# A change to a kernel

A Trainium2 kernel in raw Bass. Each change is traced through the code before it is run; then its result is given, and at the end why.

## The inputs

From the reference program:

~~~python
D_MODEL = 1024
BATCH = 1
SEQ = 256
DEPTH = 2
CHUNK = 64
EPS = 1e-6
ROPE_BASE = 10000.0
RET_HEADS = 4
RET_DIM = 128
RET_VDIM = 128
ATT_HEADS = 8
ATT_DIM = 64
ATT_LEFT_CHUNKS = 8
REL_CLIP = 128
REL_SIZE = CHUNK - 1 + REL_CLIP + 1
SB_HEADS = 16
SB_DIM = 64
SB_BLOCK = 128
N_EXPERTS = 16
N_GROUPS = 4
TOP_K = 2
D_EXPERT = 512
N_EVEN = (DEPTH + 1) // 2
N_ODD = DEPTH // 2
RET_W = RET_HEADS * RET_DIM
RET_VW = RET_HEADS * RET_VDIM
ATT_W = ATT_HEADS * ATT_DIM
EVEN_IN = 2 * RET_W + 2 * RET_VW + 3 * ATT_W
EVEN_MIX = RET_VW + ATT_W
EVEN_SPLITS = (RET_W, 2 * RET_W, 2 * RET_W + RET_VW, 2 * RET_W + 2 * RET_VW,
               2 * RET_W + 2 * RET_VW + ATT_W, 2 * RET_W + 2 * RET_VW + 2 * ATT_W)
SB_W = SB_HEADS * SB_DIM
ODD_IN = 3 * SB_W
HEAD_DIM = 64
N_A_LAYERS = DEPTH // 2
N_B_LAYERS = DEPTH - N_A_LAYERS
MEM_LEN = 256
MEM_HEADS = 4
MEM_W = MEM_HEADS * HEAD_DIM
RWKV_HEADS = (D_MODEL - MEM_W) // HEAD_DIM
RWKV_W = RWKV_HEADS * HEAD_DIM
BLOCK = 128
def setup_inputs(seed=0):
    out = dict(first_inputs(seed))
    for name, value in second_inputs(seed + 1).items():
        if name != "x":
            out[name + "_2"] = value
    return out
def setup_inputs(seed=0):
    import zlib
    import numpy as np
    out = dict(_drawn_inputs(seed))
    spreads = {}
    factors = {'att_q_norm_g': 8.0,
     'att_k_norm_g': 3.64,
     'ffn_pre_norm_2': 4.765,
     'mix_norm_2': 3.517,
     'ffn_post_norm_2': 5.769,
     'mem_norm_2': 8.0,
     'mem_q_norm_2': 8.0,
     'mem_k_norm_2': 8.0,
     'a_w_up_2': 5.368,
     'a_a0_2': 3.176,
     'a_kk_scale_2': 64.0,
     'a_k_a_2': 6.016,
     'a_lnx_g_2': 52.633,
     'a_lnx_b_2': 64.0,
     'b_q_norm_2': 8.0,
     'kv_norm_2': 22.355,
     'kv_k_norm_2': 21.697,
     'rel_bias_2': 17.36}
    for name, (base, spread) in spreads.items():
        noise = np.random.default_rng([zlib.crc32(name.encode()), seed]).standard_normal(out[name].shape)
        drawn = base * np.exp(spread * noise) if base else spread * noise
        out[name] = __import__('jax').numpy.asarray(drawn.astype(out[name].dtype))
    for name, factor in factors.items():
        out[name] = (out[name] * factor).astype(out[name].dtype)
    return out
~~~

## The kernel

This version passes the check below. Parts that the changes do not touch are left out, as marked.

~~~python
import math
from contextlib import ExitStack
import numpy as np
import concourse.bass as bass
from concourse import mybir
F32 = mybir.dt.float32
F32R = mybir.dt.float32r
I32 = mybir.dt.int32
ALU = mybir.AluOpType
ACT = mybir.ActivationFunctionType
AX = mybir.AxisListType
NRAW = 7
NSPLIT = 3
# ... lines 14 to 20 stand in the diff
LAG = 6
PF = 0.9
def count(ap):
# ... lines 24 to 27 left out
class Gauge:
# ... lines 29 to 37 left out
    def matmul(self, out, lhs, rhs, start, stop):
# ... lines 39 to 48 left out
    def transpose(self, out, src, eye):
        self.us += 0.107
        self.columns += 256 * src.shape[0] / 128
    def activation(self, out, src, func, bias=0.0, scale=1.0, accum_out=None):
        if src.tensor.name == "b_ps":
            self.us -= 0.043
        return self.some(count(src), 1.0, isinstance(bias, bass.AP) + isinstance(scale, bass.AP) + (accum_out is not None))
    def tensor_reduce(self, out, src, *args, **kw):
        return self.some(count(src))
    def tensor_tensor(self, out, *args, **kw):
        return self.some(count(out))
    def tensor_copy(self, out, src):
        return self.some(count(out), 1.0 if src.tensor.name == "b_ps" else 0.5)
    def tensor_scalar(self, out, src, one, *args, **kw):
        return self.some(count(out), 1.0 if src.tensor.name == "b_ps" else 0.5, isinstance(one, bass.AP))
# ... lines 64 to 67 left out
    def memset(self, out, value):
        return self.some(0.4 * count(out)) if self.name == "pool" else self.some(count(out))
    tensor_tensor_scan = reciprocal = tensor_tensor
class Lane:
# ... lines 72 to 101 left out
    def do(self, fn, *after, back=False):
        u = self.under
        self.counts[u] = n = self.counts.get(u, 0) + 1
        if self.when is not None:
            self.when[self.name + u, n] = t = self.estimate(fn, after)
            if not back:
                self.latest = max(self.latest, t)
        if not back and not u:
            self.front = n
        self.ops.append(("op", (self.name + u, fn), flat(after)))
        return (self.name + u, n)
    def over(self):
# ... lines 114 to 184 left out
def weave(K, *streams):
# ... lines 186 to 190 left out
    def steps():
        return sum(len(l.ops) for l in K.lanes)
# ... lines 193 to 203 left out
        K.rot = streams[i][1]
# ... lines 205 to 219 left out
def bc(ap, axis, n):
    a = ap.unsqueeze(axis)
    shape = list(a.shape)
    shape[axis] = n
    return a.broadcast_to(shape)
COLS = {}
def _cols():
    at = 0
# ... lines 228 to 236 left out
    at = 0
# ... lines 238 to 242 left out
NCON = _cons()
# ... lines 244 to 247 left out
        self.K = srcs[0].shape[0] // 128
# ... lines 249 to 257 left out
    def raw(self, k, a, b, part=0):
        return self.at(self.raw_all, k, a, b, part)
    def hi(self, k, a, b, part=0):
        return self.at(self.hi_all, k, a, b, part)
    def lo(self, k, a, b, part=0):
# ... lines 263 to 280 left out
        self.K = K
# ... lines 282 to 300 left out
        K = self.K
# ... lines 302 to 310 left out
        K.act.us = max(K.act.us, self.came[k]) + 0.1 + n / 1200
        K.lows.us = max(K.lows.us, K.act.us + 0.14) + 0.1 + n / (960 if K.lows is K.dve else 450)
# ... lines 313 to 323 left out
class Core:
# ... lines 325 to 338 left out
        self.chunks = {}
# ... lines 340 to 349 left out
        self.bfree = Places(8)
# ... lines 351 to 353 left out
    def ps(self, b):
        return self.m["ps"][:, 512 * b:512 * b + 512]
    def con(self, name):
        a, n = CONS[name]
        return self.m["con"][:, a:a + n]
# ... lines 359 to 409 left out
        c.over = True
# ... lines 411 to 438 left out
        assert not self.pieces and all(c is None or c.over for c in self.last_of)
# ... lines 440 to 506 left out
    def tp(self, seq, *after):
        eye = self.con("eye")
        def fn(e):
            for o, i in seq:
                p = i.shape[0]
                x = e.transpose(o, i, eye[0:p, 0:p])
            return x
        return self.pe.do(fn, *after)
# ... lines 515 to 519 left out
        at = 128 * self.smslot
# ... lines 521 to 531 left out
    def rsqrt_logs(self, src, scale, low, *after, slot=None):
        n = src.shape[-1]
        self.smslot = self.smfree.claim() if slot is None else slot
        at = 128 * self.smslot
# ... lines 536 to 539 left out
        first = t
# ... lines 541 to 546 left out
    def rsqrt_pool(self, src, scale, low, *after, slot=None):
# ... lines 548 to 551 left out
        at = 128 * self.smslot
# ... lines 553 to 556 left out
        first = t
# ... lines 558 to 589 left out
    def making_ht(self, x, xtok, scale, shift=None, split=True, nk=8, tok=None, early=False):
# ... lines 591 to 607 left out
        for kp in range(nk // 2):
# ... lines 609 to 611 left out
            for j in range(2):
# ... lines 613 to 623 left out
                last = [a]
# ... lines 625 to 629 left out
            for fn in low:
                d = self.dve.do(fn, a, self.tf["l"])
                halves.append(d)
                last = [d]
# ... lines 634 to 642 left out
def ffn(K, norm, w_in, w_out, early=None):
    m = K.m
    X = m["x"]
    F = w_in.shape[1] // 2
    S = F // 256
    fence = K.quiet = K.fence()
    K.rot = [4, 5, 6, 7]
# ... lines 650 to 652 left out
    G = [K.ar(1536 + 512 * i, 512) for i in range(2)]
# ... lines 654 to 661 left out
        ds = [K.dve.do(lambda e, b=b: e.tensor_scalar(diag[:, 128 * b:128 * b + 128], K.con("eye"), r[:, b:b + 1], None, ALU.mult),
                       t, fence, K.ready) for b in range(2)]
        th = K.dve.do(lambda e: e.tensor_scalar(st["half"], r, 0.5, None, ALU.mult), t, fence)
        K.smfree[K.smslot] = [th]
# ... lines 666 to 672 left out
        K.bfree[b] = [st["R"]]
# ... lines 674 to 687 left out
    last = {}
# ... lines 689 to 735 left out
    for half in range(2):
        for tb in range(2):
            xs = X[:, tb, 512 * half:512 * half + 512]
            b = tb * 2 + half
            t = K.dve.do(lambda e, xs=xs, b=b, tb=tb: e.scalar_tensor_tensor(xs, K.ps(b), st["half"][:, tb:tb + 1], xs, ALU.mult, ALU.add),
                         last[tb, half], st["th"])
# ... lines 742 to 745 left out
        self.K, self.bank = K, bank
# ... lines 747 to 754 left out
        K = self.K
# ... lines 756 to 769 left out
        K = self.K
# ... lines 771 to 776 left out
        at = 16 * (3 * l + g)
        src = p.rearrange("p (c j r) -> p j c r", c=4, j=4)[:, :, :, 0:1].rearrange("p j c r -> p j (c r)")
        t = K.dve.do(lambda e: e.tensor_tensor(m["mod"][:, at:at + 16].rearrange("p (j c) -> p j c", j=4), src,
                                               K.col("adb", at, 16).rearrange("p (j c) -> p j c", j=4), ALU.add), t, K.ready)
        K.bfree[self.bank] = [t]
# ... lines 782 to 785 left out
        at = 16 * (3 * l + i // 2) + 8 * (i % 2)
        return self.K.m["mod"][:, at:at + 8], self.got[l, i // 2]
    def affine(self, l, which):
        K = self.K
# ... lines 790 to 796 left out
        K = self.K
        g, t = self.cols(l, 3 * which + 2)
        t = K.dve.do(lambda e: e.tensor_tensor(diag.rearrange("p (k n) -> p k n", k=8), bc(K.con("eye"), 1, 8), bc(g, 2, 128), ALU.mult),
                     t, free)
# ... lines 801 to 817 left out
    K.smfree[slot] = got
# ... lines 819 to 829 left out
        for k4 in range(step):
# ... lines 831 to 839 left out
class Product:
    def __init__(self, K, src, ht, hi=None, lo=None):
        self.K, self.src, self.ht = K, src, ht
# ... lines 843 to 846 left out
    def part(self, c):
        K, ht = self.K, self.ht
        w = K.take(self.src[256 * c:256 * c + 256, :], True)
        yield w.due
        first, last = self.begun == 0, self.begun == self.parts - 1
        self.begun += 1
        for half in range(2):
            for tb in range(2):
                seq = []
                for k2 in range(2):
                    k = 2 * c + k2
                    seq += three(K.ps(tb * 2 + half), self.hi(k, 128 * tb, 128 * tb + 128), self.lo(k, 128 * tb, 128 * tb + 128),
                                 w.hi(k2, 512 * half, 512 * half + 512), w.lo(k2, 512 * half, 512 * half + 512),
                                 first and k2 == 0, last and k2 == 1)
                self.toks[tb, half] = K.mm(seq, K.ok(w), ht[2 * c], ht[2 * c + 1], K.bfree[tb * 2 + half] if first else None)
                if (tb, half) != (1, 1):
                    yield
        K.done(w, self.toks[1, 1])
    def apply(self, do):
        for half in range(2):
            for tb in range(2):
                do(tb, half, self.K.ps(tb * 2 + half), self.toks[tb, half])
        self.K.tf = {n: [self.toks[1, 1]] for n in "fhl"}
# ... lines 870 to 883 left out
        add_gated.last[half] = t
        K.xtok[tb][half] = [t]
        K.gbfree = [t]
    add_gated.last = [None, None]
    return apply
def head_rms(K, T, n, sq, dim, eps, tok, free):
# ... lines 890 to 893 left out
    s_ = s if len(T.shape) == 3 else s.rearrange("p (b n) -> p b n", b=T.shape[1])
# ... lines 895 to 902 left out
    K.smfree[slot] = [t]
# ... lines 904 to 911 left out
    K.smfree[K.smslot] = [t]
# ... lines 913 to 923 left out
        K.bfree[b] = [t]
# ... lines 925 to 940 left out
        K.bfree[b] = [t]
        toks += [t] * m
    return toks
class Attention:
    def __init__(self, K, q, kb, v, negbias, causal, P, T, stat, toks, free, times=None):
        self.K, self.q, self.kb, self.v, self.negbias, self.P, self.T, self.stat, self.toks = K, q, kb, v, negbias, P, T, stat, toks
        self.n0 = 128 if causal else 256
        self.blocks = [(0, 0), (1, 0), (1, 1)] if causal else [(0, 0), (1, 0), (0, 1), (1, 1)]
# ... lines 949 to 956 left out
        K, n0 = self.K, self.n0
# ... lines 958 to 983 left out
        for d, ib, src, o, col in todo:
# ... lines 985 to 997 left out
        K = self.K
# ... lines 999 to 1004 left out
    def turned(self, p, j=None):
        K = self.K
        j = p % len(self.T) if j is None else j
        T = self.T[j]
        at = {(ib, x): o for ib, x, o, _ in self.parts(p)}
        n = 128 * len(self.blocks)
        out = []
        for x in range(2):
# ... lines 1013 to 1016 left out
            dst = T[:, n * x:n * x + n]
# ... lines 1018 to 1025 left out
    def products(self, p, out, *after, first=True, last=True):
        j, tok = self.tt[p]
        T = self.T[j]
        n = 128 * len(self.blocks)
        seq = []
# ... lines 1031 to 1040 left out
        K = self.K
        b = K.bank()
        t = self.products(p, K.ps(b)[:, 0:256], K.bfree[b])
        K.bfree[b] = [done(p, K.ps(b)[:, 0:256], t)]
# ... lines 1045 to 1068 left out
def relative_bias(K):
    F, H = K.ar(4096, 384), K.ar(5120, 2048)
    tf = K.ld("evb", F[0:8, 127:319], K.t["relb"])
    d1 = K.dve.do(lambda e: e.tensor_copy(F[0:8, 0:127], F[0:8, 127:128].broadcast_to([8, 127])), tf)
    d2 = K.dve.do(lambda e: e.tensor_copy(F[0:8, 319:384], F[0:8, 318:319].broadcast_to([8, 65])), tf)
# ... lines 1074 to 1077 left out
def even(K, ada):
    m, t = K.m, K.t
    A = K.ar
    w = t["even_w_in"][0]
    fence = K.fence()
    D = K.dve.do
    P = [A(1024 * i, 1024).rearrange("p (b n) -> p b n", b=2) for i in range(7)]
    RQ, RK, RV, RG, AQ, AK, AV = P
# ... lines 1086 to 1091 left out
    K.rot = [0, 1, 2, 3]
# ... lines 1093 to 1095 left out
        K.ahead = 0
# ... lines 1097 to 1099 left out
    K.ahead = 1
# ... lines 1101 to 1107 left out
        for tb in range(2):
# ... lines 1109 to 1134 left out
    def steps(n):
        for _ in range(n):
            ada.step()
            yield
# ... lines 1139 to 1146 left out
    sq = A(2048, 1024).rearrange("p (n d) -> p n d", d=128)
# ... lines 1148 to 1202 left out
        K.smfree[slot] = [d]
# ... lines 1204 to 1207 left out
    KB, QT = A(7168, 2048), A(1024, 1024)
# ... lines 1209 to 1224 left out
    K.rot = [0, 1, 2, 3]
    K.tf = {"f": [], "h": [last_proj], "l": [last_proj]}
# ... lines 1227 to 1250 left out
        for k4 in range(4):
# ... lines 1252 to 1261 left out
def odd(K, ada):
    m, t = K.m, K.t
    A = K.ar
    w = t["odd_w_in"][0]
    fence = K.fence()
    W, S = [0, 1, 2, 3], [4, 5, 6]
# ... lines 1268 to 1276 left out
    K.rot = S
    ada.step(OA)
    sc, sh, ta = ada.affine(1, 0)
    K.rot = W
# ... lines 1281 to 1286 left out
    over = {}
# ... lines 1288 to 1357 left out
        x = K.mm([(K.ps(b[0]), K.con("after"), l1[:, 0:512], True, False),
                  (K.ps(b[0]).rearrange("p (x n) -> p x n", x=2)[:, :, 128:256], K.con("ones"), later.rearrange("p (x n) -> p x n", x=2), False, True)],
                 st[p]["l1"], K.bfree[b[0]])
        y = K.mm([(K.ps(b[1])[:, 0:256], K.con("after"), later, True, True)], K.bfree[b[1]])
# ... lines 1362 to 1370 left out
        seq = []
# ... lines 1372 to 1377 left out
        h, l, src = hi(p, 0, 256), lo(p, 0, 256), K.ps(b)[:, 0:256]
# ... lines 1379 to 1381 left out
        K.bfree[b] = [z]
# ... lines 1383 to 1413 left out
def moe(K, ada, l):
    m, t = K.m, K.t
    A = K.ar
    fence = K.fence()
    K.widen()
    K.rot = [4, 5, 6, 7]
    H = A(0, 2048)
    at = [2048]
    def get(n, k=1):
        r = [A(at[0] + n * i, n) for i in range(k)]
        at[0] += n * k
        return r
    XS = [m["htf"][:, :], get(2048)[0]]
    GS, US, SG, DS = get(512)[0], get(512)[0], get(512)[0], get(1024)[0]
# ... lines 1428 to 1438 left out
    K.rot = [0, 1, 2, 3, 4, 5, 6]
    D = K.dve.do
# ... lines 1441 to 1450 left out
        for tb in range(2):
# ... lines 1452 to 1456 left out
    def route():
# ... lines 1458 to 1474 left out
        rw, xw, cw = m["rw"][:, 0:128], DS[:, 0:128], DS[:, 128:144]
# ... lines 1476 to 1488 left out
        K.bfree[b] = [xr]
        b = K.bank()
        p = K.ps(b)
        for half in range(2):
# ... lines 1493 to 1497 left out
        K.bfree[b] = [q]
# ... lines 1499 to 1511 left out
        for tb in range(2):
            x = D(lambda e, tb=tb: e.scalar_tensor_tensor(s[:, 16 * tb:16 * tb + 16], p[:, 16 * tb:16 * tb + 16], r[:, tb:tb + 1], cw, ALU.mult, ALU.add),
                  q, ts, xr, fence)
        K.bfree[b] = [x]
# ... lines 1516 to 1519 left out
        K.smfree[slot] = [x, *th.values(), *thh.values()]
# ... lines 1521 to 1560 left out
        K.bfree[b] = [a, c]
# ... lines 1562 to 1567 left out
    def steps(n):
        for _ in range(n):
            ada.step()
            yield
    got = []
    (start, th, thh, tpm, tcm, tcnt), _ = weave(K, (route(), K.rot, 0), (steps(12 - EN if l == 0 else 0), K.rot, HM))
    K.rot = [4, 5, 6, 7]
    free = {}
    lanes = (K.pe, K.act, K.dve)
    def fr(name, i=0):
        return free.get((name, i), start)
# ... lines 1579 to 1602 left out
        for tb in range(2):
# ... lines 1604 to 1617 left out
        K.bfree[b] = [q]
# ... lines 1619 to 1625 left out
        x = D(lambda e: e.tensor_scalar(CR[i], p[:, 0:256], 0.0, None, ALU.is_gt), q, fr("ct", i))
        K.bfree[b] = [x]
# ... lines 1628 to 1647 left out
        for k4 in range(2):
# ... lines 1649 to 1669 left out
        K.bfree[b] = [y]
# ... lines 1671 to 1679 left out
        K.bfree[b] = [q]
# ... lines 1681 to 1684 left out
        K.bfree[b] = [q]
# ... lines 1686 to 1700 left out
    def scatter(ds, ct, tds, tct, nds, nct, a=False, z=False):
# ... lines 1702 to 1706 left out
    def maybe(least, at, body):
# ... lines 1708 to 1713 left out
        for ln, ops, under, base in keep:
            inner = ln.ops
            ln.ops, ln.under = ops, under
            more = [(ln.name + u, base.get(u, 0), n - base.get(u, 0)) for u, n in ln.counts.items() if n > base.get(u, 0)]
# ... lines 1718 to 1729 left out
    for p_ in range(8):
# ... lines 1731 to 1747 left out
        def more(js):
# ... lines 1749 to 1755 left out
        q1 = maybe(65, "g", lambda: [maybe(129, "m", more([2, 3])), more([1])()])
# ... lines 1757 to 1764 left out
        the = {}
        def more(js):
            def body():
                for j in js:
                    a = xt["xs", 1] if j == 1 else gather2(p_, j)
                    q, u_ = rows_in(w, extra, xUS, a, ("xxs", 0), ("xus", 0))
                    s_ = silu(turn(xHE[j - 1], xt[j], ("xhe", j)), xXS[:, 0:512], ("xxs", 0))
# ... lines 1772 to 1784 left out
        q1 = maybe(65, "u", lambda: [more([1])(), maybe(129, "m", more([2, 3]))])
# ... lines 1786 to 1792 left out
        def more(js):
# ... lines 1794 to 1802 left out
        q1 = maybe(65, "d", lambda: [more([1])(), maybe(129, "m", more([2, 3]))])
# ... lines 1804 to 1807 left out
    for half in range(2):
        for tb in range(2):
            apply(tb, half, K.ps(2 * tb + half), q[half])
    K.gbfree = [K.fence()]
    K.tf = {n: [K.fence()] for n in "fhl"}
# ... lines 1813 to 1815 left out
    def get(self, n):
        for r in self.aps:
            if r[1] + n <= r[2]:
                r[1] += n
                return r[0][:, r[1] - n:r[1]]
        raise AssertionError(f"no room for {n}: {[r[2] - r[1] for r in self.aps]}")
# ... lines 1822 to 1834 left out
    for tb in range(2):
# ... lines 1836 to 1839 left out
        K.bfree[b[tb]] = [x]
    K.smfree[free] = [x]
    K.tf = {n_: [tp_] for n_ in "fhl"}
# ... lines 1843 to 1849 left out
def mem_att(K, q, tq, KB, V, tkv, room, free, done, q2=None):
    T, sq, QT = room.get(1024), room.get(512), room.get(512)
    times = None
    if q2 is None:
        q2 = q.rearrange("p (b h) d -> p b (h d)", b=2)
        r, n, slot = yield from head_rms(K, q, 8, sq.rearrange("p (n d) -> p n d", d=64), 64, 1e-6, tq, free)
# ... lines 1856 to 1859 left out
    att = Attention(K, lambda p: QT[:, 256 * p:256 * p + 256], lambda p: KB[:, 512 * p:512 * p + 512],
                    lambda h, jb: V[:, 256 * jb + 64 * h:256 * jb + 64 * h + 64], None, False,
                    [(room.get(512), room.get(512))], [T], K.m["st"][:, 48:64], lambda p: [tt, tkv], free, times)
    yield from att.run(2, done)
    if times:
        K.smfree[slot] = [att.ex[1]]
def rstd_row(K, r, tr, diag, R, fence, free_slot):
    ds = [K.dve.do(lambda e, b=b: e.tensor_scalar(diag[:, 128 * b:128 * b + 128], K.con("eye"), r[:, b:b + 1], None, ALU.mult),
                   tr, fence, K.ready) for b in range(2)]
    K.smfree[free_slot] = [ds]
    b = K.bank()
    t = K.mm([(K.ps(b)[:, 128 * i:128 * i + 128], K.con("ones"), diag[:, 128 * i:128 * i + 128], i == 0, i == 1)
              for i in range(2)], ds, K.bfree[b])
    t = K.act.do(lambda e: e.activation(R, K.ps(b)[:, 0:256], ACT.Copy), t, fence)
    K.bfree[b] = [t]
# ... lines 1875 to 1881 left out
        K.xtok[tb][half] = [t]
    return apply
class BeforeAmix:
    def __init__(self, K):
        self.K = K
        self.over = []
# ... lines 1888 to 1899 stand in the diff
    def stats(self):
        next(self.kv)
    def turned(self):
        for _ in range(5):
            next(self.kv)
def amix(K):
    m, t = K.m, K.t
    w = t["a_w_in"][0]
    if not K.early:
        K.quiet = K.fence()
        K.early = BeforeAmix(K)
# ... lines 1911 to 1923 stand in the diff
    tw0 = K.ld("aw", GU, t["a_g_up"][0], fence)
    tw = K.ld("aw", LG, t["a_lnx_g"].broadcast_to([128, 768]), fence)
    tw = K.ld("aw", LB, t["a_lnx_b"].broadcast_to([128, 768]), fence)
    ka1 = m["ka1"]
    tka = K.dve.do(lambda e: e.tensor_scalar(ka1[:, 0:6], K.col("ka", 0, 6), -1.0, 1.0, ALU.mult, ALU.add), K.ready, fence)
    tka = K.dve.do(lambda e: e.tensor_scalar(ka1[:, 6:12], K.col("w0", 0, 6), 0.5, None, ALU.mult), K.ready, fence)
    tka = K.dve.do(lambda e: e.tensor_scalar(ka1[:, 12:18], K.col("a0", 0, 6), 0.5, None, ALU.mult), K.ready, fence)
    ht, tR = [], []
    D, A, P_, G = K.dve.do, K.act.do, K.pool.do, K.mm
    PR = room.get(3 * 257).rearrange("p (f n) -> p f n", f=3)
    z = D(lambda e: e.memset(PR[:, :, 0:1], 0.0), fence)
    df = room.get(768)
    DF = df.rearrange("p (f n) -> p f n", f=3)
    st = {"pr": [z], "df": [fence]}
    def shift(banks, tm, mus, outs, free):
        n = len(mus)
        for j in range((n + 1) // 2):
            f = min(2, n - 2 * j)
            p = K.ps(banks[j]).rearrange("p (f n) -> p f n", f=2)[:, 0:f, :]
            x = D(lambda e, j=j, f=f, p=p: e.tensor_tensor(PR[:, 2 * j:2 * j + f, 1:257], p, bc(R, 1, f), ALU.mult), tm, tR, st["pr"])
            K.bfree[banks[j]] = [x]
            yield
        y = P_(lambda e: e.tensor_tensor(DF[:, 0:n, :], PR[:, 0:n, 0:256], PR[:, 0:n, 1:257], ALU.subtract), x, st["df"])
# ... lines 1947 to 1954 left out
    LO, tlo = room.get(512), []
    WA, SGL = LO[:, 0:256], LO[:, 256:512]
    qm = room.get(512)
    def narrow():
        b, tm = yield from projecting_f(K, w, 2304, ht)
        q = D(lambda e, pq=K.ps(b[1]): e.tensor_tensor(qf.rearrange("p (f n) -> p f n", f=2), pq.rearrange("p (f n) -> p f n", f=2), bc(R, 1, 2), ALU.mult), tm, tR, fence)
        K.bfree[b[1]] = [q]
# ... lines 1962 to 1971 left out
    RK = rk.rearrange("p (f n) -> p f n", f=2)
    hs = [slice(0, 64), slice(64, 128)]
    BH, KH, VF = ([room.get(256) for _ in range(2)] for _ in range(3))
    PE_, BON = ([room.get(4) for _ in range(2)] for _ in range(2))
    prep = room.get(2048)
    SW, CS, AA, DD, EP, EQ, KK, SQ = (prep[:, 256 * j:256 * j + 256] for j in range(8))
    RR = room.get(256)
    free = {}
    def fr(*names):
        return [free.get(n, fence) for n in names]
    def project(p):
# ... lines 1983 to 1996 left out
        c, part = project.v, int(p > 0 and p % 2 == 0)
# ... lines 1998 to 2006 left out
    rT, kT = RK[:, 0, :], RK[:, 1, :]
# ... lines 2008 to 2010 left out
    def prepare(p, banks, tm, o=None):
# ... lines 2012 to 2029 left out
        s = D(lambda e: e.tensor_tensor_scan(CS, SCAN, SW, 0.0, ALU.mult, ALU.add), s1, tc, fr("cs"))
        yield
        d = P_(lambda e: e.tensor_tensor(DD, CS, SW, ALU.subtract), s, fr("dd"))
        free["sw"] = [d]
        ep = A(lambda e: e.activation(EP, CS, ACT.Exp, scale=-C0), s, fr("ep"))
        eq = A(lambda e: e.activation(EQ, CS, ACT.Exp, scale=C0), s, fr("eq"))
        yield
        dd = A(lambda e: e.activation(DD, DD, ACT.Exp, scale=-C0), d)
        free["cs"] = [dd]
        yield
        kk = A(lambda e: e.activation(KK, kT, ACT.Copy, scale=K.col("kks", p, 1)), o, fr("kk"), K.ready)
        q = A(lambda e: e.activation(SQ, KK, ACT.Square), kk, fr("sq"))
        yield
        b2 = K.bank()
        x = G([(K.ps(b2)[:, 2 * tb:2 * tb + 2], SQ[:, 128 * tb:128 * tb + 128], K.con("two")[:, 0:128:64], True, True) for tb in range(2)],
# ... lines 2045 to 2049 left out
        free["sq"] = [x]
        yield
        r64 = RR.rearrange("p (b h n) -> p b h n", b=2, h=2)
        n = A(lambda e: e.activation(r64, bc(rr.rearrange("p (b h) -> p b h", b=2), 3, 64), ACT.Copy), n, fr("rr"))
# ... lines 2054 to 2056 left out
        x = K.tp([(K.ps(b2)[:, 128 * tb:128 * tb + 128], RR[:, 128 * tb:128 * tb + 128]) for tb in range(2)], n, K.bfree[b2])
        yield
        free["rr"] = [x]
# ... lines 2060 to 2069 stand in the diff
        u2 = P_(lambda e: e.tensor_tensor(BH[i], KK, EQ, ALU.mult), bb, eq, fr(("bh", i)))
        free["kk"] = [u2]
        yield
        a1 = D(lambda e: e.tensor_scalar(AA, AA, K.col("ka", p, 1), ka1[:, p:p + 1], ALU.mult, ALU.add), bb)
        yield
        a2 = D(lambda e: e.tensor_tensor(kT, kT, AA, ALU.mult), a1, kk)
# ... lines 2076 to 2084 stand in the diff
        yield
        v = D(lambda e: e.scalar_tensor_tensor(kT, rT, K.col("rk", p, 1), kT, ALU.mult, ALU.mult), a2, u3)
        yield
        b3 = K.bank()
        x = G([(K.ps(b3)[:, 2 * tb:2 * tb + 2], kT[:, 128 * tb:128 * tb + 128], K.con("two")[:, 0:128:64], True, True) for tb in range(2)],
              v, K.bfree[b3])
        yield
        x = A(lambda e: e.activation(BON[i], K.ps(b3)[:, 0:4], ACT.Copy), x, fr(("bon", i)))
        K.bfree[b3] = [x]
        free["rkv"] = [u4, x]
# ... lines 2095 to 2103 stand in the diff
    FP, AT, SS = room.get(384), room.get(256), room.get(256)
    YP, Q, BV = room.get(512), room.get(256), [room.get(256) for _ in range(2)]
    yv = YP[:, 0:256].rearrange("p (b h n) -> p b h n", b=2, h=2)
    two = K.con("two")
    def matrices(p, rd):
        i = p % 2
# ... lines 2110 to 2118 stand in the diff
            yield
        ttok = tt
        free["vf", i] = [x]
# ... lines 2122 to 2127 stand in the diff
                for h in range(2):
                    fn(h, NB_[h], T[h])
                    ends[h] = max(l.latest for l in K.lanes)
# ... lines 2131 to 2174 stand in the diff
                free[src, h] = [x]
            return go
# ... lines 2177 to 2185 stand in the diff
                free[src, h] = [free.get((src, h)), x]
            return go
        bo = BON[i].rearrange("p (b h) -> p b h", b=2)
        bv = P_(lambda e: e.tensor_tensor(BV[i].rearrange("p (b h n) -> p b h n", b=2, h=2), TOK[:, :, 3, :].rearrange("p b (h n) -> p b h n", h=2),
                                          bc(bo, 3, 64), ALU.mult), rd["bon"], ttok, fr(("bv", i)))
        free["bon", i] = [bv]
# ... lines 2192 to 2206 stand in the diff
            z_ = P_(lambda e: e.tensor_copy(v2(B["w"])[:, :, 0:64], TOK[:, :, 2, hs[h]]), ttok, fr(("w", h)))
# ... lines 2208 to 2223 stand in the diff
            free["y", h] = [x]
            free["w", h] = [x]
            t_["cur"] = "x"
        def horner(out, last):
# ... lines 2228 to 2235 stand in the diff
                    free["x", h] = [y]
                    free["d", h] = [x]
                else:
                    y = D(lambda e: e.tensor_tensor(B[out], B["x"], pp, ALU.subtract), x, fr((out, h)))
                K.bfree[b] = [y]
                t_["cw"] = y
                if cur != "x":
                    free[cur, h] = [x]
                t_["cur"] = out
            return go
        yield from steps(lkv)
        yield from steps(gt)
        yield from steps(w0)
        yield from steps(horner("w", False))
        yield from steps(horner("y", False))
        yield from steps(horner("w", True))
        while p and p - 1 not in outs:
            yield
        bf = [K.bank(), K.bank()]
        for c in range(3):
            tb, half = c // 2, c % 2
            rows = slice(64 * half, 64 * half + 64)
            o = K.ps(bf[half])[:, 128 * tb:128 * tb + 128]
            x = G([(o, TOK[rows, tb, 0, :], WW[rows, :, tb, 64:128], True, False),
                   (o, TOK[rows, tb, 1, :], TOK[rows, tb, 3, :], False, True)], T[0]["cw"], T[1]["cw"], ttok, K.bfree[bf[half]])
            if c:
# ... lines 2262 to 2275 stand in the diff
        for c in range(3):
            tb, half = c // 2, c % 2
            y = D(lambda e, c=c, o=K.ps(bf[half])[:, 128 * tb:128 * tb + 128]: e.scalar_tensor_tensor(
                FP[:, 128 * c:128 * c + 128], o, PE_[i][:, c:c + 1], two, ALU.mult, ALU.mult), x, rd["pe"], fr("fp"))
        for c in (1, 2):
# ... lines 2281 to 2291 stand in the diff
    def states(p, y, y2, q1, o):
        i = p % 2
        at = [FP[:, 0:128], SS[:, 0:128], SS[:, 128:256]]
        ts = [y]
        for c in (1, 2):
            b = K.bank()
            x = G([(K.ps(b)[:, 0:128], AT[:, 128 * (c - 1):128 * c], at[c - 1], True, True)], ts[-1], y2, K.bfree[b])
# ... lines 2299 to 2306 left out
        for c in (1, 2, 3):
            tb, half = c // 2, c % 2
            rows = slice(64 * half, 64 * half + 64)
            x = G([(K.ps(b)[rows, 128 * tb:128 * tb + 128], Q.rearrange("p (b n) -> p b n", b=2)[:, tb, rows], at[c - 1], True, True)],
                  q1, ts[c - 1], K.bfree[b])
# ... lines 2312 to 2320 left out
    def outputs(p, y, y2, q1, o, bv):
        o = yield from states(p, y, y2, q1, o)
        i = p % 2
        y4 = YP[:, 0:256].rearrange("p (n d) -> p n d", d=64)
        z4 = YP[:, 256:512].rearrange("p (n d) -> p n d", d=64)
# ... lines 2326 to 2392 left out
    def all_preparing():
# ... lines 2394 to 2397 left out
        b, tm, q1 = yield from narrow()
# ... lines 2399 to 2433 left out
    yt, outs, rd, pr, mkv, hfree, begun = {}, {}, {}, {}, [], [], []
# ... lines 2435 to 2439 left out
def shared_kv(K):
# ... lines 2441 to 2445 left out
    kr = K.ar(0, 1536).rearrange("p (b n) -> p b n", b=2)
    sq = K.ar(1536, 1536)
# ... lines 2448 to 2500 left out
def bmix(K):
    m, t = K.m, K.t
    A, D, G = K.act.do, K.dve.do, K.mm
# ... lines 2504 to 2509 left out
    E = K.early
# ... lines 2511 to 2514 left out
    slot, MKB, MV = E.slot, E.MKB, E.MV
# ... lines 2516 to 2536 left out
    def queries():
        yield from until(lambda: E.over)
        over = K.fence()
        r, tr = K.row_stats(m["x"], K.xtok, hf[:, 1024:2048], over)
        rs = K.smslot
        for g in range(2):
# ... lines 2543 to 2555 left out
            sq = hf[:, 1024:1024 + 128 * n].rearrange("p (b n d) -> p b n d", b=2, d=64)
# ... lines 2557 to 2613 left out
    def memory():
        yield from turn_bias()
        yield from until(lambda: tqm)
        room = Room(slot[:, 3584:4096], m["gb"][:, :], m["afree"][:, :])
# ... lines 2618 to 2680 left out
def program(nc, t, which=ALL):
    stack = ExitStack()
    with stack:
# ... lines 2684 to 2709 left out
        sems = {k: stack.enter_context(nc.semaphore(f"s_{k}")) for k in keys}
# ... lines 2711 to 2726 left out
def layout(inputs):
# ... lines 2728 to 2744 left out
    out["relb"] = np.ascontiguousarray(a["att_rel_bias"][0][:, ::-1])
    out.update(constants())
    return out
def constants():
    i = np.arange(128)
    con = np.zeros((128, NCON), np.float32)
    def put(name, v):
        a, n = CONS[name]
        con[:, a:a + n] = v
    put("eye", np.eye(128))
    put("flip", -np.eye(128)[::-1])
# ... lines 2756 to 2759 left out
    put("iota", np.arange(256)[None, :])
    put("fold", i[:, None] % 32 == np.arange(16)[None, :])
    d = np.arange(0, 128, 2, dtype=np.float32) / np.float32(128)
    inv = (np.float32(10000.0) ** (-d)).astype(np.float32)
    ang = np.arange(256, dtype=np.float32)[:, None] * inv[None, :]
    c, s = np.cos(ang).astype(np.float32), np.sin(ang).astype(np.float32)
    c2 = np.concatenate([c, c], 1).reshape(2, 128, 128).transpose(1, 0, 2).reshape(128, 256)
    s2 = np.concatenate([-s, s], 1).reshape(2, 128, 128).transpose(1, 0, 2).reshape(128, 256)
    dt = []
    for h in range(4):
        lg = np.log(1.0 - 2.0 ** (-5.0 - h))
        for jb, ib in ((0, 0), (0, 1), (1, 1)):
            tj, ti = i[:, None] + 128 * jb, i[None, :] + 128 * ib
            dt.append(np.where(tj // 64 <= ti // 64, np.exp(lg * np.abs(ti - tj)), 0.0) * 128 ** -0.5)
    mask = np.zeros((128, 256))
    mask[0:64, 192:256] = BIG
    evc = np.concatenate([c2, s2] + dt + [mask], axis=1).astype(np.float32)
    om = np.zeros((128, 384), np.float32)
    om[:, 0:128] = om[:, 256:384] = np.where(i[:, None] < i[None, :], 0.0, -BIG)
    r, c = i[:, None], i[None, :]
# ... lines 2780 to 2786 stand in the diff
    dist = np.maximum(255 - np.arange(384), 0)
    large = 16 + (np.log(np.maximum(dist, 1).astype(np.float32) / np.float32(16)) / np.float32(math.log(2048 / 16)) * np.float32(16)).astype(np.int32)
    bucket = np.where(dist < 16, dist, np.minimum(large, 31))
    onehot = (np.arange(32)[:, None] == bucket[None, :]).astype(np.float32)
    return {"con": con, "evc": evc, "oddm": om, "amc": amc, "bmc": bmc, "onehot": onehot}
def kernel(**inputs):
# ... lines 2793 to 2796 left out
    for name, a in layout(inputs).items():
        a = np.ascontiguousarray(a)
# ... lines 2799 to 2804 left out
~~~

## The check

Each version is built for the chip and then run in the instruction-level simulator with its race detector on. The run must end, and the outputs must be finite and agree with the reference within bounds. A version can fail by a data race, a semaphore race, a deadlock, NaN or inf, wrong values, a read of memory that it has not written, or a refusal by the build. The simulator fills memory that was never written with NaN and refuses most reads of bytes that still belong to an earlier tile. The race detector takes semaphore waits and drains, with what follows from them, as order. Queue order serves between TensorE's matmuls and transposes, except in the row-tile case below; on another engine it does not order a compute instruction's write after an earlier compute instruction's read, whatever the distance. It also counts as data races, when nothing orders them, two engines on one PSUM bank and 32-partition quadrant, reads included; two matmuls from different row tiles of one tiling mode into one bank and quadrant; and two Pool instructions in which different Q7 cores both read or both write the same 16 partitions, the cores being counted from each operand's start partition. A wait on an engine's compute instruction covers its earlier compute instructions. Most reads of SBUF or PSUM bytes last written under another tensor's name are refused, padding included.

## Change 1, to the kernel above

~~~diff
--- before.py
+++ after.py
@@ -14,7 +14,7 @@
 BIG = 1e30
 HA, HC = 0.5, 0.5
 BM, BK, BQ, BP = 4, 2, 0, 0
-RA, RB, RD = 0, 2, 1
+RA, RB, RD = -0.5, 1, 0
 OA, OB, OC = 2, 0, 0
 HM = 0.5
 EN = 4
@@ -1888,12 +1888,10 @@
     def begin(self):
         K, t = self.K, self.K.t
         room = Room(K.ar(3584, 8704))
-        self.work, self.MKB, self.MV, self.KR, self.MC, self.rest = (room.get(n) for n in (4096, 1024, 512, 2048, 896, 128))
+        self.work, self.MKB, self.MV, self.KR, self.MC, self.rest = (room.get(n) for n in (4096, 1024, 512, 1024, 640, 128))
         self.tm = mem_load(K, K.m["htf"], K.quiet)
         self.tc = K.ld("amc", self.MC, t["amc"], K.quiet)
-        self.KR = [self.KR[:, 1024 * i:1024 * i + 1024].rearrange("p (b h n) -> p b h n", b=2, h=2) for i in range(2)]
-        self.zero = [K.dve.do(lambda e, i=i, s=s, h=h: e.memset(self.KR[i][s, :, h, :], 0.0), K.quiet)
-                     for i in range(2) for s, h in ((slice(64, 128), 0), (slice(0, 64), 1))]
+        self.KR = [self.KR[:, 512 * i:512 * i + 512].rearrange("p (s n) -> p s n", s=2) for i in range(2)]
         kk, sq, tmp = self.work[:, 2048:2560], self.work[:, 2560:3072], self.work[:, 3072:4096]
         self.kv = mem_kv(K, 0, K.m["htf"], self.tm, kk.rearrange("p (b n) -> p b n", b=2), sq, tmp, self.MKB, self.MV, K.quiet,
                          lambda: self.over.append(True))
@@ -1911,13 +1909,13 @@
         K.early.begin()
     E = K.early
     work, MKB, MV, MC, KR = E.work, E.MKB, E.MV, E.MC, E.KR
-    tc, zero, over = E.tc, E.zero, E.over
+    tc, over = E.tc, E.over
     fence = [K.fence(), K.borrow((3, 4, 5, 6))]
     room = Room(K.ar(0, 3584), m["raw"][:, 3 * 2048:7 * 2048], m["gb"][:, :], m["ca"][:, :], m["ms"][:, :], m["afree"][:, :], E.rest, K.con("iota"))
     cat = room.get(2048).rearrange("p (b n) -> p b n", b=2)
     R = room.get(256)
     diag, qf, junk = work[:, 0:256], work[:, 256:768], work[:, 1024:2048]
-    MSI, M16U, M16L, ME, SCAN = MC[:, 0:256], MC[:, 256:384], MC[:, 384:512], MC[:, 512:640], MC[:, 640:896]
+    MSI, M16U, M16L, ME, EYE, SCAN = MC[:, 0:128], MC[:, 128:192], MC[:, 192:256], MC[:, 256:320], MC[:, 320:384], MC[:, 384:640]
     W2, GU, LG, LB = (room.get(768) for _ in range(4))
     K.ld("aw", W2[0:64, :], t["a_w_up"][0], fence)
     K.ld("aw", W2[64:128, :], t["a_a_up"][0], fence)
@@ -2060,10 +2058,7 @@
         n = D(lambda e: e.tensor_tensor(KK, KK, K.ps(b2)[:, 0:256], ALU.mult), x, kk)
         K.bfree[b2] = [n]
         yield
-        k4 = KK.rearrange("p (b n) -> p b n", b=2)
-        for s_, h in ((hs[0], 0), (hs[1], 1)):
-            u1 = D(lambda e, s_=s_, h=h: e.tensor_tensor(KR[i][s_, :, h, 0:128], k4[s_], DD.rearrange("p (b n) -> p b n", b=2)[s_], ALU.mult),
-                   n, dd, fr(("kr", i)), zero)
+        u1 = D(lambda e: e.tensor_tensor(KR[i][:, 0, :], KK, DD, ALU.mult), n, dd, fr(("kr", i)))
         free["dd"] = [u1]
         yield
         bb = P_(lambda e: e.tensor_tensor(KK, KK, AA, ALU.mult), u1, s2)
@@ -2076,9 +2071,7 @@
         free["aa"] = [a2]
         u3 = P_(lambda e: e.tensor_tensor(KH[i], kT, EQ, ALU.mult), a2, eq, fr(("kh", i)))
         free["eq"] = [u3]
-        for s_, h in ((hs[0], 0), (hs[1], 1)):
-            u4 = D(lambda e, s_=s_, h=h: e.tensor_tensor(KR[i][s_, :, h, 128:256], rT.rearrange("p (b n) -> p b n", b=2)[s_],
-                                                          EP.rearrange("p (b n) -> p b n", b=2)[s_], ALU.mult), o, ep, fr(("kr", i)), zero)
+        u4 = D(lambda e: e.tensor_tensor(KR[i][:, 1, :], rT, EP, ALU.mult), o, ep, fr(("kr", i)))
         yield
         e1 = D(lambda e: e.tensor_copy(PE_[i], EP[:, 63:256:64]), ep, fr(("pe", i)))
         free["ep"] = [u4, e1]
@@ -2095,9 +2088,10 @@
         return {"bh": u2, "kh": u3, "kr": [u1, u4], "vf": o, "pe": e1, "bon": x}
     NB_ = []
     more = m["htf"]
-    for big in (more, work[:, 0:2048]):
-        q = {k: big[:, 512 * j:512 * j + 512] for j, k in enumerate(("lr", "kr", "d", "d2"))}
+    for big in (more, work[:, 0:1024]):
+        q = {k: big[:, 256 * j:256 * j + 256] for j, k in enumerate(("lr", "kr", "d", "d2"))}
         q.update({k: (work[:, 2048 + 1024 * len(NB_) + 256 * j:2048 + 1024 * len(NB_) + 256 * j + 256]) for j, k in enumerate("exyw")})
+        q["e"] = q["e"][:, 0:128]
         NB_.append(q)
     WW = work[:, 2048:4096].rearrange("p (h q b n) -> p h q b n", h=2, q=4, b=2)[:, :, 3]
     TOK = room.get(1024).rearrange("p (b s n) -> p b s n", b=2, s=4)
@@ -2110,9 +2104,8 @@
         tt = []
         for tb in range(2):
             b = K.bank()
-            ins = [(0, BH[i][:, 128 * tb:128 * tb + 128]), (1, KH[i][:, 128 * tb:128 * tb + 128]), (3, VF[i][:, 128 * tb:128 * tb + 128])]
-            x = K.tp([(K.ps(b)[:, 128 * s:128 * s + 128], a) for s, a in ins], rd["bh"], rd["kh"], rd["vf"], K.bfree[b])
-            x = G([(K.ps(b)[:, 256:384], KR[i][:, tb, h, 0:128], K.con("eye"), h == 0, h == 1) for h in range(2)], rd["kr"])
+            x = K.tp([(K.ps(b)[:, 128 * s:128 * s + 128], a[:, 128 * tb:128 * tb + 128])
+                      for s, a in enumerate((BH[i], KH[i], KR[i][:, 0, :], VF[i]))], rd["bh"], rd["kh"], rd["vf"], rd["kr"], K.bfree[b])
             x = A(lambda e, tb=tb, p_=K.ps(b): e.activation(TOK[:, tb, :, :], p_.rearrange("p (s n) -> p s n", s=4), ACT.Copy), x, fr("tok"))
             K.bfree[b] = [x]
             tt.append(x)
@@ -2122,6 +2115,11 @@
         T = [dict(), dict()]
         def v2(ap):
             return ap.rearrange("p (b n) -> p b n", b=2)
+        def blocks(out, lhs, rhs, first=True, last=True):
+            return [(out[r], lhs[r], rhs[r], first, last) for r in hs]
+        def chunks(b, at, n, lhs, rhs):
+            return [(K.ps(b)[hs[c % 2], at + n * (c // 2):at + n * (c // 2) + n], lhs(slice(64 * c, 64 * c + 64)), rhs(slice(64 * c, 64 * c + 64)),
+                     True, True) for c in range(4)]
         ends = [0.0, 0.0]
         def steps(*fns):
             for fn in fns:
@@ -2131,44 +2129,41 @@
                     yield (ends[1 - h],) if ends[1 - h] else None
         def s1(h, B, t_):
             b = K.bank()
-            x = G([(K.ps(b)[:, 256 * tb:256 * tb + 256], BH[i][:, 128 * tb:128 * tb + 128], KR[i][:, tb, h, :], True, True)
-                   for tb in range(2)], rd["bh"], rd["kr"], K.bfree[b])
-            x = D(lambda e, pp=K.ps(b): e.tensor_tensor(v2(B["lr"]), v2(pp), bc(MSI, 1, 2), ALU.mult), x, tc, fr(("lr", h)))
+            x = G(chunks(b, 0, 128, lambda c: BH[i][hs[h], c], lambda c: KR[i][hs[h], :, c]), rd["bh"], rd["kr"], K.bfree[b])
+            x = D(lambda e, pp=K.ps(b)[:, 0:256]: e.tensor_tensor(v2(B["lr"]), v2(pp), bc(MSI, 1, 2), ALU.mult), x, tc, fr(("lr", h)))
             K.bfree[b] = [x]
             t_["lr"] = x
         def s2(h, B, t_):
             b = K.bank()
-            x = G([(K.ps(b)[:, 128 * tb:128 * tb + 128], KR[i][:, tb, h, 0:128], BH[i][:, 128 * tb:128 * tb + 128], True, True)
-                   for tb in range(2)], K.bfree[b])
-            y = D(lambda e, pp=K.ps(b)[:, 0:256]: e.tensor_tensor(v2(B["d"][:, 0:256]), v2(pp), bc(M16L, 1, 2), ALU.mult), x, fr(("d", h)))
-            x = D(lambda e, pp=K.ps(b)[:, 0:256]: e.tensor_tensor(v2(B["e"]), v2(pp), bc(ME, 1, 2), ALU.mult), x, fr(("e", h)))
+            x = G(chunks(b, 0, 64, lambda c: KR[i][hs[h], 0, c], lambda c: BH[i][hs[h], c]), K.bfree[b])
+            y = D(lambda e, pp=K.ps(b)[:, 0:128]: e.tensor_tensor(v2(B["d"][:, 0:128]), v2(pp), bc(M16L, 1, 2), ALU.mult), x, fr(("d", h)))
+            x = D(lambda e, pp=K.ps(b)[:, 0:128]: e.tensor_tensor(v2(B["e"]), v2(pp), bc(ME, 1, 2), ALU.mult), x, fr(("e", h)))
             K.bfree[b] = [x]
             t_["e"] = x
-            lt = v2(B["lr"])[:, :, 0:128]
-            y = D(lambda e: e.tensor_tensor(v2(B["d"][:, 256:512]), lt, bc(M16U, 1, 2), ALU.mult), t_["lr"], fr(("d", h)))
+            lt = v2(B["lr"])[:, :, 0:64]
+            y = D(lambda e: e.tensor_tensor(v2(B["d"][:, 128:256]), lt, bc(M16U, 1, 2), ALU.mult), t_["lr"], fr(("d", h)))
             t_["d"] = y
-            y = D(lambda e: e.tensor_tensor(v2(B["x"]), bc(K.con("eye"), 1, 2), v2(B["d"][:, 256:512]), ALU.subtract), y, fr(("x", h)))
+            y = D(lambda e: e.tensor_tensor(v2(B["x"][:, 0:128]), bc(EYE, 1, 2), v2(B["d"][:, 128:256]), ALU.subtract), y, fr(("x", h)))
             t_["x"] = y
         def s3(h, B, t_):
             b = K.bank()
-            x = G([(K.ps(b)[:, 256 * tb:256 * tb + 256], KH[i][:, 128 * tb:128 * tb + 128], KR[i][:, tb, h, :], True, True)
-                   for tb in range(2)], rd["kh"], rd["kr"], K.bfree[b])
-            x = D(lambda e, pp=K.ps(b): e.tensor_tensor(v2(B["kr"]), v2(pp), bc(MSI, 1, 2), ALU.mult), x, tc, fr(("krm", h)))
+            x = G(chunks(b, 0, 128, lambda c: KH[i][hs[h], c], lambda c: KR[i][hs[h], :, c]), rd["kh"], rd["kr"], K.bfree[b])
+            x = D(lambda e, pp=K.ps(b)[:, 0:256]: e.tensor_tensor(v2(B["kr"]), v2(pp), bc(MSI, 1, 2), ALU.mult), x, tc, fr(("krm", h)))
             K.bfree[b] = [x]
             t_["kr"] = x
-        def sq(src, dst, xin, xout, last):
+        def sq(src, dst, last):
             def go(h, B, t_):
                 S_, O_ = B[src], B[dst]
                 b = K.bank()
                 seq = []
                 for tb in range(2):
-                    c = slice(128 * tb, 128 * tb + 128)
-                    ct = slice(256 + 128 * tb, 256 + 128 * tb + 128)
-                    seq.append((K.ps(b)[:, c], S_[:, ct], S_[:, c], True, True))
+                    c = slice(64 * tb, 64 * tb + 64)
+                    ct = slice(128 + 64 * tb, 192 + 64 * tb)
+                    seq += blocks(K.ps(b)[:, c], S_[:, ct], S_[:, c])
                     if not last:
-                        seq.append((K.ps(b)[:, ct], S_[:, c], S_[:, ct], True, True))
+                        seq += blocks(K.ps(b)[:, ct], S_[:, c], S_[:, ct])
                 x = G(seq, t_[src], K.bfree[b])
-                n = 256 if last else 512
+                n = 128 if last else 256
                 y = A(lambda e, pp=K.ps(b): e.activation(O_[:, 0:n], pp[:, 0:n], ACT.Copy), x, fr((dst, h)))
                 K.bfree[b] = [y]
                 t_[dst] = y
@@ -2177,9 +2172,9 @@
         def ap(src, xin, xout):
             def go(h, B, t_):
                 b = K.bank()
-                x = G([(K.ps(b)[:, 128 * tb:128 * tb + 128], B[src][:, 128 * tb:128 * tb + 128], B[xin][:, 128 * tb:128 * tb + 128], True, True)
-                       for tb in range(2)], t_[src], t_[xin], K.bfree[b])
-                y = D(lambda e, pp=K.ps(b)[:, 0:256]: e.tensor_tensor(B[xout], B[xin], pp, ALU.add), x, t_[xin], fr((xout, h)))
+                x = G([q for tb in range(2) for c in (slice(64 * tb, 64 * tb + 64),) for q in blocks(K.ps(b)[:, c], B[src][:, c], B[xin][:, c])],
+                      t_[src], t_[xin], K.bfree[b])
+                y = D(lambda e, pp=K.ps(b)[:, 0:128]: e.tensor_tensor(B[xout][:, 0:128], B[xin][:, 0:128], pp, ALU.add), x, t_[xin], fr((xout, h)))
                 K.bfree[b] = [y]
                 t_[xout] = y
                 free[xin, h] = [y]
@@ -2192,15 +2187,15 @@
         yield from steps(s1)
         yield from steps(s2)
         yield from steps(s3)
-        yield from steps(sq("d", "d2", None, None, False))
+        yield from steps(sq("d", "d2", False))
         yield from steps(ap("d2", "x", "y"))
-        yield from steps(sq("d2", "d", None, None, False))
+        yield from steps(sq("d2", "d", False))
         yield from steps(ap("d", "y", "x"))
-        yield from steps(sq("d", "d2", None, None, True))
+        yield from steps(sq("d", "d2", True))
         yield from steps(ap("d2", "x", "y"))
         def lkv(h, B, t_):
             b = K.bank()
-            x = G([(K.ps(b)[:, 64 * tb:64 * tb + 64], v2(B["kr"])[:, tb, 0:128], TOK[:, tb, 3, hs[h]], True, True) for tb in range(2)],
+            x = G([q for tb in range(2) for q in blocks(K.ps(b)[:, 64 * tb:64 * tb + 64], v2(B["kr"])[:, tb, 0:64], TOK[:, tb, 3, hs[h]])],
                   t_["kr"], ttok, K.bfree[b])
             y = A(lambda e, pp=K.ps(b)[:, 0:128]: e.activation(v2(B["w"])[:, :, 64:128], v2(pp), ACT.Copy), x, fr(("w", h)))
             K.bfree[b] = [y]
@@ -2208,16 +2203,16 @@
             t_["rhs"] = [y, z_]
         def gt(h, B, t_):
             b = K.bank()
-            x = G([(K.ps(b)[:, 128 * tb:128 * tb + 128], B["e"][:, 128 * tb:128 * tb + 128], B["y"][:, 128 * tb:128 * tb + 128], True, True)
-                   for tb in range(2)], t_["e"], t_["y"], K.bfree[b])
-            y = A(lambda e, pp=K.ps(b)[:, 0:256]: e.activation(B["d"][:, 0:256], pp, ACT.Copy), x, fr(("d", h)))
+            x = G([q for tb in range(2) for c in (slice(64 * tb, 64 * tb + 64),) for q in blocks(K.ps(b)[:, c], B["e"][:, c], B["y"][:, c])],
+                  t_["e"], t_["y"], K.bfree[b])
+            y = A(lambda e, pp=K.ps(b)[:, 0:128]: e.activation(B["d"][:, 0:128], pp, ACT.Copy), x, fr(("d", h)))
             K.bfree[b] = [y]
             t_["g"] = y
             free["e", h] = [x]
         def w0(h, B, t_):
             b = K.bank()
-            x = G([(K.ps(b)[:, 128 * tb:128 * tb + 128], B["y"][:, 128 * tb:128 * tb + 128], B["w"][:, 128 * tb:128 * tb + 128], True, True)
-                   for tb in range(2)], t_["y"], t_["rhs"], K.bfree[b])
+            x = G([q for tb in range(2) for c in (slice(128 * tb, 128 * tb + 128),)
+                   for q in blocks(K.ps(b)[:, c], B["y"][:, 64 * tb:64 * tb + 64], B["w"][:, c])], t_["y"], t_["rhs"], K.bfree[b])
             y = A(lambda e, pp=K.ps(b)[:, 0:256]: e.activation(B["x"], pp, ACT.Copy), x, fr(("x", h)))
             K.bfree[b] = [y]
             t_["w0"] = y
@@ -2228,8 +2223,8 @@
             def go(h, B, t_):
                 cur = t_["cur"]
                 b = K.bank()
-                x = G([(K.ps(b)[:, 128 * tb:128 * tb + 128], B["d"][:, 128 * tb:128 * tb + 128], B[cur][:, 128 * tb:128 * tb + 128], True, True)
-                       for tb in range(2)], t_["g"], t_["w0"], t_.get("cw"), K.bfree[b])
+                x = G([q for tb in range(2) for c in (slice(128 * tb, 128 * tb + 128),)
+                       for q in blocks(K.ps(b)[:, c], B["d"][:, 64 * tb:64 * tb + 64], B[cur][:, c])], t_["g"], t_["w0"], t_.get("cw"), K.bfree[b])
                 pp = K.ps(b)[:, 0:256]
                 if last:
                     y = D(lambda e: e.tensor_tensor(B[out], pp, B["x"], ALU.subtract), x, fr((out, h)))
@@ -2262,14 +2257,15 @@
                 x = G([(K.ps(bf[half])[hs[h], 256:384], WW[rows, h, tb, 0:64], TOK[rows, tb, 0, :], True, True) for h in range(2)])
         yield
         bq = K.bank()
-        G([(K.ps(bq)[hs[h], 128 * tb:128 * tb + 128], WW[:, h, tb, 0:64], v2(NB_[h]["lr"])[:, tb, 128:256], True, True)
-           for tb in range(2) for h in range(2)], T[0]["lr"], T[1]["lr"], K.bfree[bq])
+        for half in range(2):
+            G([(K.ps(bf[half])[hs[h], 384 + 64 * tb:448 + 64 * tb], WW[hs[half], h, tb, 0:64], v2(NB_[h]["lr"])[hs[half], tb, 64:128], True, True)
+               for tb in range(2) for h in range(2)], T[0]["lr"], T[1]["lr"], K.bfree[bq])
         for h in range(2):
             B = NB_[h]
             for tb in range(2):
-                o = K.ps(bq)[:, 256 + 128 * tb + 64 * h:256 + 128 * tb + 64 * h + 64]
-                xy = G([(o, v2(B["kr"])[:, tb, 128:256], TOK[:, tb, 3, hs[h]], True, False),
-                        (o, v2(B["lr"])[:, tb, 128:256], v2(B["w"])[:, tb, 64:128], False, True)], T[h]["kr"])
+                o = K.ps(bq)[:, 128 * tb + 64 * h:128 * tb + 64 * h + 64]
+                xy = G(blocks(o, v2(B["kr"])[:, tb, 64:128], TOK[:, tb, 3, hs[h]], True, False) +
+                       blocks(o, v2(B["lr"])[:, tb, 64:128], v2(B["w"])[:, tb, 64:128], False, True), T[h]["kr"])
             free["w", h] = free["lr", h] = free["krm", h] = [xy]
         free["tok"] = [xy, bv]
         yield
@@ -2281,11 +2277,14 @@
             o = AT[:, 128 * (c - 1):128 * c]
             y2 = D(lambda e, c=c, o=o, p=K.ps(bf[c % 2])[:, 256:384]: e.tensor_tensor(o, p, two, ALU.mult), x, fr("at"))
             y3 = P_(lambda e, o=o: e.tensor_tensor(o, o, K.con("eye"), ALU.add), y2)
-        K.bfree[bf[0]] = K.bfree[bf[1]] = [y2]
-        for h in range(2):
-            q1 = D(lambda e, h=h: e.tensor_tensor(v2(Q)[hs[h]], v2(K.ps(bq)[hs[h], 0:256]), KR[i][hs[h], :, h, 128:256], ALU.add), xy, rd["kr"], fr("q"))
+        for half in range(2):
+            def part(ap):
+                return v2(ap)[:, :, 64 * half:64 * half + 64]
+            q1 = D(lambda e, o=part(Q), a=v2(K.ps(bf[half])[:, 384:512]), r=part(KR[i][:, 1, :]): e.tensor_tensor(o, a, r, ALU.add),
+                   xy, rd["kr"], fr("q"))
         free["kr", i] = [q1]
-        o = D(lambda e: e.tensor_copy(YP[:, 0:256], K.ps(bq)[:, 256:512]), xy, fr("yp"))
+        K.bfree[bf[0]] = K.bfree[bf[1]] = [y2, q1]
+        o = D(lambda e: e.tensor_copy(YP[:, 0:256], K.ps(bq)[:, 0:256]), xy, fr("yp"))
         K.bfree[bq] = [o]
         free["bh", i] = free["kh", i] = [x]
         return y, y3, q1, o, bv
@@ -2780,7 +2779,8 @@
     same, b16 = r // 64 == c // 64, r // 16 == c // 16
     scan = np.ones((128, 256))
     scan[:, ::64] = 0
-    amc = np.concatenate([same & (r < c), same & (r <= c), b16 & (r < c), b16 & (r > c), same & (r > c) & ~b16, scan], axis=1).astype(np.float32)
+    amc = np.concatenate([np.concatenate([a[0:64, 0:64], a[64:128, 64:128]]) for a in
+                          (same & (r < c), same & (r <= c), b16 & (r < c), b16 & (r > c), same & (r > c) & ~b16, r == c)] + [scan], axis=1).astype(np.float32)
     d = np.concatenate([128 + r - c, r - c], axis=1)
     bmc = np.concatenate([np.where((d >= 0) & (d <= 128) if g == 0 else (d >= 0) & (d % (4, 16)[g - 1] == 0), 0.0, BIG)
                           for g in range(3)], axis=1).astype(np.float32)
~~~

### Trace

1. Hunks in order.
 - Constants: `RA, RB, RD` become `-0.5, 1, 0`, which are stream weights.
 - `begin`: KR shrinks 2048 to 1024 columns and MC 896 to 640. The zero memsets go.
 - `amix` head: `zero` is dropped. MC is cut into 64-wide masks plus EYE and SCAN.
 - `prepare`: u1 and u4 each become one full-width write of KR[i][:, 0, :] and KR[i][:, 1, :].
 - `NB_`: lr, kr, d, d2 are 256 wide and e is 128.
 - `matrices` start: four transposes per bank fill TOK.
 - Helpers `blocks` and `chunks` appear. s1, s2, s3, sq, ap, lkv, gt, w0 and horner become 64-row matmuls.
 - Tail: the WW x lr product moves from bank bq into columns 384:512 of `bf[half]`. xy moves to bq columns 0:256. q1 reads bf, and the release of bf moves below q1.
 - `constants`: amc is repacked.

2. Spaces and the mask table. The pieces total 4096+1024+512+1024+640+128 = 7424 columns, less than before. amc has six 64-column arrays (384) plus scan (256), which is 640 and equals MC. The cuts 0:128, 128:192, 192:256, 256:320, 320:384, 384:640 follow the concatenation order: strict, inclusive, M16U, M16L, ME, identity, scan. Each block takes rows and columns 0:64 for partitions 0-63 and 64:128 for partitions 64-127, so a partition holds its own chunk's mask. This closes.

3. Is KR now read where it was never written? Each KR[i] is 512 columns viewed as (s, 256). u1 writes s=0 and u4 writes s=1, on all 128 partitions. `"kr": [u1, u4]` is what s1, s3 and the transposes wait on. The zero padding was needed only by full-height matmuls; every new read selects `hs[h]` or takes both heads on purpose. This closes at the u1 and u4 lines.

4. TOK. `enumerate((BH[i], KH[i], KR[i][:, 0, :], VF[i]))` puts KR at s=2, where `z_` and TOK[..., 2, ...] expect it. Four times 128 columns is one bank, and the wait carries bh, kh, vf, kr and bfree. This closes.

5. Do `chunks` put two row tiles into one bank and quadrant? For h=0 all four matmuls contract on partitions 0-63, so there is one row tile. Trips c=0 and c=2 write partitions 0-63 at columns 0 and 128 (n=128); c=1 and c=3 write 64-127. For h=1 the row tile is 64-127, in a separately claimed bank. Shapes: lhs [64, 64], rhs [64, 2, 64], out [64, 128]. The mask is then per partition and the result is [p, tb, 128]. This closes.

6. `blocks` takes `out[r], lhs[r], rhs[r]`, so row tile 0 writes quadrants 0-1 and row tile 64 writes quadrants 2-3: never the same quadrant. In xy the order is start r0, start r1, add r0, add r1. The Trainium skill's PSUM page says a first matmul clears bits over its bank on the quadrants it writes, so the r1 start leaves r0's bits alone. The next (tb, h) group starts only after both adds. This closes.

7. Widths: sq uses 0:128 for L and 128:256 for its transpose, `ct = slice(128 + 64 * tb, 192 + 64 * tb)`. s2 writes d[0:128] and d[128:256] the same way. x and y are 128 wide in ap; w0 and horner then use all 256, written by their own full-width outputs. gt reads e[0:128] and y[0:128] and writes d[0:128], which horner reads as 64 per tb. All are written before being read.

8. bq's first writer is now xy, whose listed wait is only `T[h]["kr"]`. Is bq's release still awaited? The two half products just above carry `K.bfree[bq]`, and xy follows them on TensorE, so the wait has been passed. This closes.

9. Bank bf by hand. In the c loop, c=0 writes bf[0] 0:128; c=1 writes bf[1] 0:128 and then 256:384; c=2 writes bf[0] 128:256 and then 256:384. `x` ends as the last c=2 matmul. Then come, with no assignment:
 `G([(K.ps(bf[half])[hs[h], 384 + 64 * tb:448 + 64 * tb], WW[hs[half], h, tb, 0:64], ...`
 for half 0 and 1. Their row tile is half and their bank is bf[half], the row tile already used there, so TensorE against TensorE is clean. The columns do not overlap the earlier ones. Token order: x, G(half 0), G(half 1), four xy.

10. Who reads bf next? After the yield:
 `y = D(... o, PE_[i][:, c:c + 1], two, ...), x, rd["pe"], fr("fp"))`
 VectorE reads bf[0] 0:128 on all partitions at c=0, waiting for `x` only. The half products come after `x` on TensorE and are not covered. At c=0 the DVE may read bf[0] while G(half 0) writes bf[0] 384:512 on partitions 0-63 (h=0) and 64-127 (h=1). At c=1 it meets bf[1] and G(half 1) likewise. The columns differ, but the bank and quadrants are equal.

11. Is there another order? The reverse direction would need the G's to wait on y, but y is issued later; their waits are the lr tokens and the old bq release. Forward: `rd["pe"]` is e1, an earlier VectorE copy, and `fr("fp")` is an earlier pair's release. The y2 line `..., x, fr("at"))` also reads bf[1] and bf[0] 256:384 after `x` alone. Of the reads of bf, only q1 waits for `xy`, and it is behind y and y2. In the earlier version the WW x lr product went to bq, so waiting for `x` was enough for bf.

12. Could another stream's VectorE work, issued at the single yield, wait on a TensorE instruction later than the half products and so order y? It could for some pair, depending on `weave`. The code that sets this is left out, as is K.mm, so no such wait is shown for all six pairs. One pair without it is enough.

13. The rest of the tail. q1 waits for xy, which is later than both half products, and adds v2(bf[half][384:512]) to KR[i][:, 1] on tokens 128*tb+64*half+n, matching the columns written. The bf release `[y2, q1]` covers y as an earlier VectorE instruction. One PSUM operand per VectorE instruction keeps q1 legal. The copy of bq 0:256 waits for xy.

14. qf overlap: d for h=1 now lies on work 512:768, inside qf. The guards on qf's readers are left out, so this stays open and carries no weight.

15. Weighing: algebra, masks, shapes and row tiles hold. The fault met is step 10: VectorE reads of banks bf[0] and bf[1] ordered only after `x`, beside later TensorE writes into those banks. The Trainium skill's PSUM page counts different columns of one bank and quadrant as a collision, and the check's race detector does so too. The forecast is a data race on a PSUM bank; only an incidental wait from another stream for every pair would hide it.

Verdict before the run: it fails with a data race (chance of passing: 13 in 100).

### Result

The version failed with a data race.

~~~text
PsumBankConflict: PSUM bank conflict (core 0): DVE READ(b_ps) and the earlier PE WRITE(b_ps) both use PSUM bank 2, partitions 0-31, and nothing orders them: the earlier instruction is PE instruction #4815 and engine DVE is only synchronized with PE instructions through #4812.
Prior Instruction I-12591 :  PE Matmult out=[dt.float32@b_ps_set+1472:[[4096, 64], [1, 64]]] in=[dt.float32@b_htf_set+192:[[2048, 64], [1, 64]], dt.float32@b_ar_set+6528:[[12288, 64], [1, 64]]] start_tensor_calc=True stop_tensor_calc=True tile_size=(64, 64) tile_position=(0, 0) 
Current Instruction I-27724 : DVE TensorScalarPtr wait:S[s_pe]>=885 out=[dt.float32@b_raw_set+13843:[[14336, 128], [1, 128]]] in=[dt.float32@b_ps_set+1024:[[4096, 128], [1, 128]], dt.float32@b_raw_set+12547:[[14336, 128], [1, 1]], dt.float32@b_con_set+640:[[1040, 128], [1, 128]]] op0=AluOpType.mult reverse0=False op1=AluOpType.mult reverse1=False apply_transpose=False is_tensor_scalar_addr=False is_scalar_tensor_tensor=True is_tensor_tensor_scan=False negate_second_output=False  update:S[s_dve]++1
~~~

## Trying a fix

Step 10 found it. PE #4815 writes ps+1472, column 448 of bank 2, the half 0, tb=1, h=0 product. The DVE read at ps+1024 is `y` for c=0, synchronized only through #4812. `y` and `y2` need a token covering both unassigned half products.

~~~diff
--- before.py
+++ after.py
@@ -2259,5 +2259,5 @@
         bq = K.bank()
         for half in range(2):
-            G([(K.ps(bf[half])[hs[h], 384 + 64 * tb:448 + 64 * tb], WW[hs[half], h, tb, 0:64], v2(NB_[h]["lr"])[hs[half], tb, 64:128], True, True)
+            x = G([(K.ps(bf[half])[hs[h], 384 + 64 * tb:448 + 64 * tb], WW[hs[half], h, tb, 0:64], v2(NB_[h]["lr"])[hs[half], tb, 64:128], True, True)
                for tb in range(2) for h in range(2)], T[0]["lr"], T[1]["lr"], K.bfree[bq])
         for h in range(2):
~~~

After the patch `x` is the half 1 product, so `y` and `y2` wait for every TensorE write into both `bf` banks; the `xy` matmuls after it write only `bq`. The release of `bh` and `kh` moves later, which is safe, and no wait points forward, so no deadlock arises. The qf overlap with `d` stays open, but the first pair's writes of `d` come before this tail. A hidden second fault remains the main risk. Chance of passing: 87 in 100.

The patched version passed the check.

The pass confirms that binding `x` to the half products orders `y` and `y2` after both, which cures the fault; the patched version was not run on a chip. Given up is the overlap of the bf[0] reads with the half 1 products, which write only bf[1]; the `bh` and `kh` releases also move later. A token kept for each half, and given to the reads of its own bank, would also order them and would spare the c=0 read that wait. No race over `qf` was reported, though the guards on its readers are left out.

## Why change 1 failed

The rule is in the Trainium skill's PSUM page: TensorE writing and VectorE reading one bank and quadrant collide even at disjoint columns. Before the change this product went to `bq`, read by q1 only after `xy`, so `x` was enough for `bf`. A chip on which the two overlap raises PSUM_COLLISION and can return wrong data, so a chip is harmed too.

The trace in hindsight. Step 10, after step 9's token order, decided it.

Step 12 rested on left-out code in `weave` and `K.mm`; the result shows that no such wait covered the reported pair. Step 11's reading of `fr("fp")` as an earlier release is a guess, since its setter is not printed. Step 14's `qf` doubt was left open. The kernel before the change already laid `lr` and `kr` of h=1 over parts of `qf`, and the patched version passed the race detector with `kr` and `d` there; the ordering lines themselves are not printed.

To carry over. When a matmul is moved into a PSUM bank that already has a reader, check that the two are ordered one way or the other, directly or through other waits, wherever they share a 32-partition quadrant, even if the columns are disjoint. Here that meant a wait token at or after the moved matmul.
